# A change to a kernel

A Trainium2 kernel in raw Bass. Each change is traced through the code before it is run; then its result is given, and at the end why.

## The inputs

From the reference program:

~~~python
D_MODEL = 1024
BATCH = 1
SEQ = 256
DEPTH = 2
DEC_BATCH = 8
DEC_SEQ = 1
PAST_LEN = 2048
PAGE_SIZE = 128
MLA_HEADS = 4
QK_NOPE = 64
QK_ROPE = 32
QK_HEAD = QK_NOPE + QK_ROPE
V_HEAD = 128
Q_RANK = 384
KV_RANK = 256
ROPE_THETA = 10000.0
GLA_HEADS = 4
GLA_DK = 32
GLA_DV = 64
GLA_GATE_RANK = 16
GLA_TAU = 16.0
GLA_CHUNK = 64
POOL_WINDOWS = (2, 4, 8, 16)
POOL_GROUP = 64
POOL_WIDTH = POOL_GROUP * len(POOL_WINDOWS)
POOL_BUF = max(POOL_WINDOWS) - 1
MLA_OUT = MLA_HEADS * V_HEAD
GLA_OUT = GLA_HEADS * GLA_DV
D_MIX = MLA_OUT + GLA_OUT + POOL_WIDTH
IN_SIZES = (Q_RANK, KV_RANK, QK_ROPE, GLA_HEADS * GLA_DK, GLA_HEADS * GLA_DK, GLA_HEADS * GLA_DV, GLA_GATE_RANK, GLA_OUT, POOL_WIDTH)
D_IN = sum(IN_SIZES)
N_MEM = 256
XA_HEADS = 4
XA_HEAD = D_MODEL // XA_HEADS
D_FF = 4 * D_MODEL
Q_BLOCK = 128
EPS = 1e-6
kernel_name = 'hybrid_mla_gla_pool_decoder_step'
~~~

The reference program's inputs, by name, type and shape:

~~~text
x_prompt: float32 [1, 256, 1024]
x_sample: float32 [8, 1, 1024]
mem_prompt: float32 [1, 256, 1024]
cache_mla_latent: float32 [160, 2, 128, 256]
cache_mla_krope: float32 [160, 2, 128, 32]
state_gla: float32 [8, 2, 4, 32, 64]
state_pool: float32 [8, 2, 15, 256]
cache_mem_k: float32 [8, 2, 256, 4, 256]
cache_mem_v: float32 [8, 2, 256, 4, 256]
page_table: int32 [8, 16]
norm_mix: float32 [2, 1024]
w_in: float32 [2, 1024, 1712]
g_q_lat: float32 [2, 384]
w_uq: float32 [2, 384, 4, 96]
g_kv_lat: float32 [2, 256]
w_uk: float32 [2, 256, 4, 64]
w_uv: float32 [2, 256, 4, 128]
g_qk_q: float32 [2, 96]
g_qk_k: float32 [2, 96]
w_gate_up: float32 [2, 16, 128]
b_gate: float32 [2, 128]
g_gla_out: float32 [2, 64]
w_pool: float32 [2, 4, 64, 64]
pool_scale: float32 [2, 256]
w_out: float32 [2, 1024, 1024]
norm_xa: float32 [2, 1024]
norm_mem: float32 [2, 1024]
w_xq: float32 [2, 1024, 1024]
w_xk: float32 [2, 1024, 1024]
w_xv: float32 [2, 1024, 1024]
g_xq: float32 [2, 256]
g_xk: float32 [2, 256]
w_xo: float32 [2, 1024, 1024]
norm_mlp: float32 [2, 1024]
w_ff1: float32 [2, 1024, 4096]
w_ff2: float32 [2, 4096, 1024]
~~~

## The kernel

This version passes the check below. Parts that the changes do not touch are left out, as marked.

~~~python
import concourse.bass as bass
from concourse import mybir
from contextlib import ExitStack
FP32, F32R = mybir.dt.float32, mybir.dt.float32r
ALU = mybir.AluOpType
ACT = mybir.ActivationFunctionType
AXX = mybir.AxisListType.X
DEPTH, D, P = 2, 1024, 128
KD = D // P
TP, B = 256, 8
T = TP + B
H = 4
NOPE, ROPE = 64, 32
QK = NOPE + ROPE
PG, PAGES = 128, 16
# ... lines 16 to 22 left out
UNIT = 2048
# ... lines 24 to 30 left out
CQ, CKV, KR, GQ, GK, GV, GLOW, GR, UU, NZ = 0, 3, 5, 6, 7, 8, 5, 10, 12, 14
IN_TILES = NZ // 2
G_MIX, G_XA, G_MLP, G_MEM, G_QL, G_KV, G_Q, G_K, G_KR4, B_GATE, G_GLA, G_POOL, G_XQ, G_XK, NG = \
    0, 8, 16, 24, 32, 35, 37, 38, 39, 40, 41, 42, 44, 46, 48
M_UQ, M_UK, M_UV, M_UKT, M_GATE, M_POOL, NMAT = 0, 1152, 1664, 2688, 3712, 3840, 4096
# ... lines 36 to 56 left out
SIGNALS = dict(
# ... lines 58 to 60 left out
    gate_soft=0, gate_exp=0, soft_exp=0, dec_exp=0, x_exp=0, xs_exp=0,
# ... lines 62 to 65 left out
    gate_in=0, gate_la=0, gate_dec=0, qbd_ready=0, att_ready=0, gvs_ready=0, gst_ready=0, gla_state=0, gla_raw=0, mix_side=0,
# ... lines 67 to 79 left out
def decoder(nc, units, xt, memt, pages, table, gains, mats, consts, gstate, pstate, pstate_nat,
            o_y, o_lat, o_kr, o_glap, o_glas, o_u, o_pool, o_mk, o_mv, gvs):
    ctx = ExitStack()
    with ctx:
# ... lines 84 to 94 left out
        sq, sq_r = twin("sq", [P, KD, T])
# ... lines 96 to 101 left out
        mat = sb("mat", [P, NMAT])
        con = sb("con", [P, NC])
        gall = sb("gall", [P, DEPTH, NG])
        gain = sb("gain", [P, NG])
        ones = sb("ones", [P, P])
        latT, latT_r = twin("latT", [P, PAGES, 256])
        big, big_r = twin("big", [P, 2 * PAGES * 288])
# ... lines 109 to 131 left out
        sprod = sb("sprod", [QK, H, B])
        gqk = sb("gqk", [P, 4])
        ptab = sb("ptab", [1, B * PAGES], mybir.dt.int32)
        nmx = sb("nmx", [P, H, 2])
        psum_p = sb("psum_p", [P, H, 2])
        bl = sb("bl", [P, 4])
# ... lines 138 to 143 left out
        def within(t, at, *shape):
            names = "abc"[:len(shape)]
            n = 1
            for k in shape:
                n *= k
            v = t[:, at:at + n]
            return v.rearrange(f"p ({' '.join(names)}) -> p {' '.join(names)}", **dict(zip(names, shape)))
        sq_f, qkA_f, qkB_f, xg_f, mix_f, z_f = (v[:, :, :].rearrange("p k t -> p (k t)") for v in (sq, qkA, qkB, xg, mix, z))
        latT_f = latT[:, :, :].rearrange("p g c -> p (g c)")
        lat = within(big, 0, 2, PAGES, 288)
        ring_f = ring[:, :, :].rearrange("p s n -> p (s n)")
        raw, normed, att, gvn, S, kendn, vb, qbd = (within(ring_f, 0, 6, TP), within(ring_f, 1536, 6, TP), within(ring_f, 3072, 4, 256),
                                                    within(ring_f, 4096, 4, 256), within(ring_f, 5120, 4, 256),
                                                    within(ring_f, 6144, 4, P), within(ring_f, 6656, B, 64), within(ring_f, 7168, 4, TP))
        pT = within(ring_f, 0, 4, 384)
        pooled, gst = within(y, 2 * T, 2, T), within(tmp, 2 * T, B, 64)
        kmT, vm = within(latT_f, 0, 8, NM), within(latT_f, 2048, 2, D)
        kraw = within(qkA_f, 0, 8, NM)
        vp = within(m, 0, 2, 512)
        o4 = within(qkB_f, 1024, 256)
        krQ = within(qkA_f, 1216, PAGES, ROPE)
        ssm = tmp[:, 512:512 + NM]
        sS, squares = within(xg_f, 0, 4, 384), within(xg_f, 0, 6, TP)
        psq = [qkA_f[:, 0:512], qkA_f[:, 512:1024], qkB_f[:, 1536:2048]]
        krS, krC = within(qkB_f, 0, 4, PG), within(qkB_f, 512, 4, PG)
        wa, wb = within(mix_f, 0, 2, 400), within(mix_f, 4 * T, 2, 400)
# ... lines 170 to 172 left out
        of_sample = tuple(m[:, c:c + 64] for c in (592, 528, 656))
        of_decode = tuple(qkA_f[:, c:c + 64] for c in (1088, 1024, 1152))
        s_sq5 = of_sample[2][:, 0:5 * B].rearrange("p (k b) -> p k b", b=B)
        s_raw, s_sq, s_norm, s_cos, s_rot = (within(m, c, 2, H * B)[0:QK] for c in (720, 784, 848, 912, 976))
        q_sin, q_swap = s_raw[:, 0, :], s_raw[:, 1, :]
        xS, xP = within(qkA_f, 0, 4, 2, NM), within(sq_f, 0, 4, 2, NM)
        hot = within(xg_f, 0, 2, B * H, B * H)
        hot_diag = [within(xg_f, 0, 2, (B * H) ** 2)[:, :, 32 * h::P + 1] for h in range(H)]
        xsS, xsP, xsO = m[:, 0:NM], y[:, 0:NM], tmp[:, 0:NM]
        mg = xg
        L_BC, L_EB, L_ENB, L_EKE, L_QD, L_KD, L_KE, L_A = range(8)
        L_SOFT = L_KE
        ident, swap, swap4, b64, rep = (con[:, c:c + P] for c in (C_ID, C_SWAP, C_SWAP4, C_B64, C_REP))
        hm = con[:, C_HM:C_HM + 4]
        band = [con[:, C_BAND + 96 - 32 * h:C_BAND + 224 - 32 * h] for h in range(H)]
        pick = [ident[:, 32 * h:32 * h + 1].broadcast_to([P, P]) for h in range(H)]
        turns = con[:, C_COS:C_COS + 2 * T].rearrange("p (n t) -> p n t", n=2)
        cosP, sinP = turns[:, 0, 0:TP], turns[:, 1, 0:TP]
        cos_s, sin_s = turns[0:QK, 0, TP:TP + 1], turns[0:QK, 1, TP:TP + 1]
        gates = sq
        w_uq = within(mat, M_UQ, 3, H, QK)
        w_uk, w_uv, w_ukt, w_pool = (within(mat, c, n, k) for c, n, k in
                                     ((M_UK, 2, 256), (M_UV, 2, 512), (M_UKT, 4, 256), (M_POOL, 2, P)))
        latT_rf, qkB_rf, sq_rf = (v[:, :, :].rearrange("p k t -> p (k t)") for v in (latT_r, qkB_r, sq_r))
        hi_mix = [within(big_r, UNIT * s, UNIT) for s in range(SLOTS)]
        wide = [within(big, UNIT * s, UNIT) for s in range(SLOTS)]
        wide_v = wide[0:2] + [within(mat, UNIT * s, UNIT) for s in range(2)]
        hi_mk = [within(sq_rf, 0, UNIT), hi_mix[1], within(latT_rf, 0, UNIT), within(latT_rf, UNIT, UNIT)]
        z_rf = z_r.rearrange("p k t -> p (k t)")
        mix_rf = mix_r.rearrange("p k t -> p (k t)")
        hi_a, hi_b = within(qkB_rf, 0, UNIT), within(mix_rf, 0, UNIT)
        hi_in = [within(latT_rf, 0, UNIT), within(latT_rf, UNIT, UNIT), hi_a, hi_b]
        hi_xq = [hi_mix[0], hi_mix[1], hi_a, hi_b]
        hi_xo = [within(latT_rf, 0, UNIT), within(z_rf, 0, UNIT), hi_mix[0], hi_mix[1]]
        hi_in2 = [within(big_r, 4608, UNIT), within(sq_rf, 0, UNIT), hi_a, hi_b]
        hi_mlp = [within(latT_rf, 0, UNIT), within(latT_rf, UNIT, UNIT), within(qkB_rf, 0, UNIT), within(sq_rf, 0, UNIT)]
        hi_x, hi_out, hi_mem = qkA_r, qkB_r, z_r[:, 0:KD, 0:NM]
        mg_r = xg_r[:, :, 0:NM]
        hi_ff, lo_ff = within(big_r, 0, 32, T), area_r
        hid = within(y, 0, 4, T)
        sems = {name: sem(name) for name in SIGNALS}
        dve_step, act_step, pool_step = sem("dve_step"), sem("act_own"), sem("pool_step")
        unit_in = [sem(f"unit_in{s}") for s in range(SLOTS)]
        wide_in = [sem(f"wide_in{s}") for s in range(SLOTS)]
        mat_in = [sem(f"mat_in{s}") for s in range(2)]
        lt_in = [sem(f"lt_in{g}") for g in range(4)]
        lat_in = [sem(f"lat_in{s}") for s in range(2)]
        half_in, x_in = sem("half_in"), [sem(f"x_in{a}") for a in range(2)]
# ... lines 221 to 223 left out
        passed = {e: sem(f"passed_{e}") for e in ("pool", "sp", "pe", "dve", "act")}
        stored, copied, gvs_out, gvs_in, tab_in = (sem(n) for n in ("stored", "copied", "gvs_out", "gvs_in", "tab_in"))
        block = ctx.enter_context(nc.Block())
        def page_numbers(engine, first):
            return nc.values_load_multi_w_load_instructions(
                ptab[0:1, bass.ds(first, PAGES)], engines=(engine,), min_val=0, max_val=pages.shape[0] // DEPTH - 1,
                skip_runtime_bounds_check_because="a page's number names a page of the pool, and the DMA checks its bounds itself")[1]
        @block.sync
        def _(sp):
            at = Counts(sems, SIGNALS)
            for l in range(DEPTH):
                def load_units(n, first, slot=0):
                    for i in range(n):
                        s = (slot + i) % SLOTS
                        sp.wait_ge(sems["unit_used"], at["unit_used"].free())
                        sp.dma_start(ring[:, s, :], units[bass.ds(l * UNITS + first + i, 1), :, :]
                                     .rearrange("a p n -> p (a n)")).then_inc(unit_in[s], 16)
                def load_memory(part, first):
                    for b in range(B - 2) if part else KEYS_LOADED:
# ... lines 243 to 245 left out
                        if part:
                            sp.wait_ge(sems["wide_used"], at["wide_used"].next())
                        sp.dma_start(wide[b - SLOTS], units[bass.ds(l * UNITS + first + b, 1), :, :]
                                     .rearrange("a p n -> p (a n)")).then_inc(wide_in[b - SLOTS], 16)
                if l == 0:
                    at["unit_used"].free()
                    first = units[0:1, :, :].rearrange("a p n -> p (a n)")
                    sp.dma_start(ring[:, 0, 0:HALF], first[:, 0:HALF]).then_inc(half_in, 16)
                    for a in range(2):
                        sp.dma_start(xT[:, 4 * a:4 * a + 4, :], xt[:, 4 * a:4 * a + 4, :]).then_inc(x_in[a], 16)
                    sp.dma_start(ring[:, 0, HALF:UNIT], first[:, HALF:UNIT]).then_inc(unit_in[0], 16)
                    load_units(IN_TILES - 1, 1, 1)
                else:
                    load_units(IN_TILES, 0)
                sp.wait_ge(sems["unit_used"], at["unit_used"].free())
                sp.sem_inc(unit_in[IN_TILES % SLOTS], 16)
                sp.wait_ge(tab_in, 16)
                sp.sem_inc(passed["sp"], 1)
                for b in range(B):
                    at_page = page_numbers(mybir.EngineType.SP, b * PAGES)
                    for pg in range(PAGES):
                        src = pages[bass.ds(at_page[pg] * DEPTH + l, 1), :, :].rearrange("a p n -> p (a n)")
                        if pg % 2 == 0:
                            sp.wait_ge(sems["pair_ready"], at["pair_ready"].free())
                        sp.dma_start(latT[:, pg, :], src[:, 0:256]).then_inc(lt_in[pg // 4], 16)
                        if b == B - 1 and pg == 7:
                            sp.wait_ge(sems["soft_t"], l + 1)
                            sp.dma_start(mg[:, :, 0:NM], memt).then_inc(mg_in, 16)
# ... lines 274 to 279 stand in the diff
                for s in (2, 3):
                    sp.dma_start(wide_v[s], units[bass.ds(l * UNITS + before_xk + U_XK + SLOTS + s, 1), :, :]
                                 .rearrange("a p n -> p (a n)")).then_inc(mat_in[s - 2], 16)
                load_memory(1, before_xk + U_XK)
                load_units(U_XO + U_FF1 + U_FF2, before_xk + U_XK + U_XV)
                at["wide_used"].next(SLOTS + 2)
            sp.wait_ge(sems["x_new"], 3 * DEPTH + 1)
            sp.dma_start(o_y, xT[:, :, :]).then_inc(y_out, 16)
            sp.wait_ge(y_out, 16)
        @block.gpsimd
        def _(pool):
            at = Counts(sems, SIGNALS)
            steps = [0]
            def wait_ge(semaphore, value):
                pool.wait_ge(semaphore, value)
                pool.sem_inc(passed["pool"], 1)
            def step(ins):
                ins.then_inc(pool_step, 1)
                steps[0] += 1
                wait_ge(pool_step, at_step(steps[0]))
            at_step = lambda n: n
            step(pool.memset(ones[:, :], 1.0))
# ... lines 302 to 309 left out
            for l in range(DEPTH):
                steps[0] = 0
                at_step = lambda n: STEP0 + l * POOL_STEPS + n
                def load(at_page, s, pgs):
                    for pg in pgs:
                        pool.dma_start(lat[:, s, pg, :], pages[bass.ds(at_page[pg] * DEPTH + l, 1), :, 256:544]
                                       .rearrange("a p n -> p (a n)")).then_inc(lat_in[s], 16)
                wait_ge(sems["x_new"], 3 * l + 1)
                pool.dma_start(mat[:, :], mats[bass.ds(l, 1), :, :].rearrange("a p n -> p (a n)")).then_inc(layer_in, 16)
# ... lines 319 to 326 left out
                wait_ge(sems["z_ready"], NZ * l + 8)
                load(at_page, 0, range(PAGES))
                wait_ge(sems["gvs_ready"], l + 1)
                pool.dma_start(gvs, gvs_n).then_inc(gvs_out, 16)
                wait_ge(sems["z_ready"], NZ * l + NZ)
# ... lines 332 to 354 left out
                pool.sem_inc(sems["pooled_ready"], 1)
# ... lines 356 to 367 left out
                pool.sem_inc(sems["km_sum"], 1)
                for h in range(H - 1):
                    wait_ge(sems["xq_sq"], H * l + h + 1)
                    step(pool.tensor_tensor(sq[:, 2 * h, :], sq[:, 2 * h, :], sq[:, 2 * h + 1, :], ALU.add))
                    pool.sem_inc(sems["xq_sum"], 1)
# ... lines 373 to 375 left out
        def _(act):
# ... lines 377 to 382 left out
            def step(ins):
                ins.then_inc(act_step, 1)
                act.wait_ge(act_step, own.next())
# ... lines 386 to 389 left out
            def d_power(of, rows, cols):
                act.wait_ge(sems["d_moment"], at["d_moment"].next())
                out, mean = of[0][0:rows, 0:cols], of[1][0:rows, 0:cols]
                step(f(out, mean, ACT.Ln))
                f(out, out, ACT.Exp, scale=-0.5).then_inc(sems["d_root"], 1)
            def split_units(n, his):
                for _ in range(n):
# ... lines 397 to 399 left out
                    f(his[s], ring[:, s, :], ACT.Copy).then_inc(sems["unit_hi"], 1)
            def split_operand(hi, x, g=None):
                for k in range(KD):
                    kw = {} if g is None else dict(scale=gain[:, g + k:g + k + 1])
                    f(hi[:, k, :], x[:, k, :], ACT.Copy, **kw).then_inc(sems["op_hi"], 1)
            def x_high(k, g):
                act.wait_ge(sems["x_part"], at["x_part"].free())
                f(hi_x[:, k, :], xT[:, k, :], ACT.Copy, scale=gain[:, g + k:g + k + 1]).then_inc(sems["op_hi"], 1)
# ... lines 408 to 414 left out
            act.sem_inc(sems["pair_sq"], 2)
            for l in range(DEPTH):
                if l == 0:
                    act.wait_ge(half_in, 16)
                    f(hi_in[0][:, 0:HALF], ring[:, 0, 0:HALF], ACT.Copy).then_inc(sems["half_hi"], 1)
# ... lines 420 to 426 left out
                    f(hi_in[0][:, HALF:UNIT], ring[:, 0, HALF:UNIT], ACT.Copy).then_inc(sems["unit_hi"], 1)
                    split_units(1, hi_in)
                    for k in range(KD):
                        x_square(k)
                    split_units(1, hi_in)
                power(P, T)
                split_units(2 if l else 1, hi_in)
                split_units(2, hi_in2)
                act.wait_ge(sems["z_ready"], NZ * l + 5)
                f(s_sq5, z[:, 0:5, TP:T], ACT.Square).then_inc(sems["s_lat_sq"], 1)
                split_units(1, hi_in2)
                d_power(of_sample, P, 2 * B)
# ... lines 439 to 450 stand in the diff
                for c in range(4):
                    f(gates[:, L_EKE, 64 * c:64 * c + 64], gates[:, L_BC, 64 * c:64 * c + 64], ACT.Exp, bias=bl[:, c:c + 1], scale=-1 / 16)
                f(ea[:, :], gates[:, L_A, TP:T], ACT.Exp, scale=1 / 16).then_inc(sems["gate_exp"], 1)
                act.wait_ge(sems["z_ready"], NZ * l + NZ)
                f(squares[:, 0:5, :], z[:, 0:5, 0:TP], ACT.Square).then_inc(sems["lat_sq"], 1)
                def fill(b, n):
                    if b == 0 and n == 0:
                        act.wait_ge(sems["gate_dec"], l + 1)
                        for h in range(H):
                            last = f(qbd[:, h, :], gates[:, L_QD, 0:TP], ACT.Copy, scale=hm[:, h:h + 1])
                        last.then_inc(sems["qbd_ready"], 1)
# ... lines 462 to 464 left out
                    elif part == 4:
                        act.wait_ge(sems["lat_ready"], l + 1)
                        act.dma_start(o_lat[bass.ds(l, 1), :, :, :].rearrange("a p c t -> (a p) c t"), z[:, CKV:CKV + 2, :]).then_inc(stored, 16)
                        act.dma_start(o_kr[bass.ds(l, 1), :, :].rearrange("a p t -> (a p) t"), z[NOPE:QK, KR, :]).then_inc(stored, 16)
                        act.dma_start(o_u[bass.ds(l, 1), :, :, :].rearrange("a p c t -> (a p) c t"), z[:, UU:UU + 2, :]).then_inc(stored, 16)
                    elif part == 10:
                        act.wait_ge(sems["gla_raw"], l + 1)
                        f(sq[:, 0:2, :], z[:, GV:GV + 2, :], ACT.Square).then_inc(sems["gla_sq"], 1)
# ... lines 473 to 482 left out
                    elif part == 31:
                        act.wait_ge(sems["soft_in"], l + 1)
                        for h in range(H):
                            for a, (c0, c1) in enumerate(((0, P), (P, 384))):
                                last = f(sS[:, h, c0:c1], sS[:, h, c0:c1], ACT.Exp, bias=nmx[:, h, a:a + 1],
                                         scale=QK ** -0.5, accum_out=psum_p[:, h, a:a + 1])
                        last.then_inc(sems["soft_exp"], 1)
                def keys(b, mem=False):
                    for pair in range(PAGES // 2):
# ... lines 492 to 497 left out
                        if b and pair == 1:
                            d_power(of_decode, P, 64)
                        if b and pair == 3:
                            exp(b - 1)
                        if mem and pair == 2:
                            act.wait_ge(mg_in, 16 * (l + 1))
                            act.wait_ge(stored, 16 * (STORES * l + 5))
                            act.sem_inc(passed["act"], 1)
                            if l == 0:
                                f(sq[:, :, 0:NM], mg[:, :, 0:NM], ACT.Square).then_inc(sems["mem_sq"], 1)
                        if mem and pair in (2, 3, 4):
                            for k in ((0, 1, 2), (3, 4), (5, 6, 7))[pair - 2]:
                                f(hi_mem[:, k, :], mg[:, k, 0:NM], ACT.Copy, scale=gain[:, G_MEM + k:G_MEM + k + 1]).then_inc(sems["op_hi"], 1)
# ... lines 511 to 519 left out
                        if pair == 3:
                            if b == 0:
                                act.wait_ge(gvs_out, 16 * (l + 1))
                            act.wait_ge(lat_in[b % 2], 16 * PAGES * (l * (B // 2) + b // 2 + 1))
# ... lines 524 to 526 left out
                def exp(b):
                    act.wait_ge(sems["dec_in"], at["dec_in"].next())
                    f(p_new[:, H * b:H * b + H], scw[:, PAGES, :], ACT.Exp, scale=QK ** -0.5)
                    f(pr[:, :, PR0:PR0 + H], scw[:, 0:PAGES, :], ACT.Exp, scale=QK ** -0.5).then_inc(sems["dec_exp"], 1)
# ... lines 531 to 613 left out
        def _(dve):
# ... lines 615 to 617 left out
            def step(ins):
                ins.then_inc(dve_step, 1)
                dve.wait_ge(dve_step, own.next())
            def wait(name):
                dve.wait_ge(sems[name], at[name].next())
            def tell(name):
                dve.sem_inc(sems[name], 1)
            def tile():
                wait("tile_ready")
                return ps[:, at["tile_ready"].slot, :]
            def freed(ins):
                ins.then_inc(sems["tile_free"], 1)
                dve.wait_ge(sems["tile_free"], at["tile_free"].next())
# ... lines 631 to 644 left out
            def split_unit(his):
                wait("unit_hi")
                s = at["unit_hi"].slot
                v.tensor_tensor(ring_r[:, s, :], ring[:, s, :], his[s].bitcast(FP32), ALU.subtract).then_inc(sems["unit_lo"], 1)
# ... lines 649 to 657 left out
            def x_low(k, g):
                wait("op_hi")
                v.scalar_tensor_tensor(xg_r[:, k, :], xT[:, k, :], gain[:, g + k:g + k + 1], hi_x[:, k, :].bitcast(FP32),
                                       ALU.mult, ALU.subtract).then_inc(sems["op_lo"], 1)
            def x_sum(k):
                wait("x_sq")
                if k:
                    step(v.tensor_tensor(rB[:, :], x_sqs[0] if k == 1 else rB[:, :], x_sqs[k % 4], ALU.add))
                    dve.sem_inc(sems["sq_used"], 2 if k == 1 else 1)
# ... lines 667 to 689 left out
            def gains_of(layer):
                step(v.tensor_copy(gain[:, :], gall[:, bass.ds(layer, 1), :].rearrange("p a n -> p (a n)")))
# ... lines 692 to 698 left out
            dve.sem_inc(sems["tile_free"], 4)
            dve.sem_inc(sems["pair_sc"], 2)
            dve.sem_inc(sems["pair_sum"], 3)
            dve.sem_inc(sems["lat_used"], 2)
            dve.sem_inc(sems["x_new"], 1)
            dve.sem_inc(sems["x_part"], 8)
            dve.sem_inc(sems["sq_used"], 4)
            for l in range(DEPTH):
                if l == 0:
                    gains_of(0)
                    wait("half_hi")
                    v.tensor_tensor(ring_r[:, 0, 0:HALF], ring[:, 0, 0:HALF], hi_in[0][:, 0:HALF].bitcast(FP32),
                                    ALU.subtract).then_inc(sems["half_lo"], 1)
# ... lines 712 to 714 left out
                    v.tensor_tensor(ring_r[:, 0, HALF:UNIT], ring[:, 0, HALF:UNIT], hi_in[0][:, HALF:UNIT].bitcast(FP32),
                                    ALU.subtract).then_inc(sems["unit_lo"], 1)
                    split_unit(hi_in)
                    for k in range(KD):
                        x_sum(k)
                    split_unit(hi_in)
# ... lines 721 to 727 left out
                for i in range(NZ):
                    if i % 2 == 0 and i // 2 < IN_TILES - 2 and (l or i):
                        split_unit(hi_in if i < 4 else hi_in2)
                    freed(v.tensor_tensor(z[:, i, :], tile()[:, 0:T], rB[:, :], ALU.mult))
                    tell("z_ready")
                    if i == 5 and l == 0:
                        dve.wait_ge(con_in, 16)
                        freed(v.tensor_copy(turns[:, :, 0:TP], tile().rearrange("p (n t) -> p n t", n=2)))
                        step(v.tensor_reduce(sel[:, :], ident.rearrange("p (q r) -> p r q", q=4), AXX, ALU.add))
                    elif i == 7:
                        t = tile()
                        step(v.tensor_scalar(of_sample[1][:, 0:B], t[:, 0:B], 1 / 384, EPS, ALU.mult, ALU.add))
                        step(v.tensor_scalar(of_sample[1][:, B:2 * B], t[:, B:2 * B], 1 / 256, EPS, ALU.mult, ALU.add))
                        tell("d_moment")
                        freed(v.tensor_copy(gqk[:, :], t[:, 16:20]))
                    elif i == 8:
                        d_newton(of_sample, P, 2 * B)
                        for k in range(5):
                            c0 = 0 if k < 3 else B
                            step(v.scalar_tensor_tensor(z[:, k, TP:T], z[:, k, TP:T], gain[:, G_QL + k:G_QL + k + 1],
                                                        of_sample[0][:, c0:c0 + B], ALU.mult, ALU.mult))
                        tell("s_lat")
                    elif i == 9:
                        dve.wait_ge(layer_in, 64 * (l + 1))
                        for s in range(2):
                            step(v.tensor_copy(wuq_b[:, s, :, 0:256], w_uk))
                        step(v.tensor_copy(s_raw[NOPE:QK, 1, :].rearrange("p (h b) -> p h b", b=B),
                                           z[NOPE:QK, KR, TP:T].unsqueeze(1).broadcast_to([ROPE, H, B])))
                        t = tile()
# ... lines 757 to 768 stand in the diff
                                                        of_sample[0][0:QK, 32 * j:32 * j + 32], ALU.mult, ALU.mult))
# ... lines 770 to 783 stand in the diff
                        step(v.tensor_scalar(qg[:, :, :], s_rot[0:NOPE, 0, :].rearrange("p (h b) -> p h b", b=B),
                                             gain[0:NOPE, G_K:G_K + 1], None, ALU.mult))
                        step(v.tensor_tensor(sprod[:, :, :], s_rot[:, 0, :].rearrange("p (h b) -> p h b", b=B),
                                             s_rot[:, 1, :].rearrange("p (h b) -> p h b", b=B), ALU.mult))
                        tell("s_ready")
                        freed(v.tensor_copy(gvs_n, tile()[0:B, 0:256]))
                        tell("gvs_ready")
                at["unit_hi"].skip()
                freed(v.tensor_copy(qt[:, :, :, :], tile()[:, 0:64].rearrange("p (c h b) -> p c b h", c=2, h=H)))
                key_queries(0)
                key_queries(1)
# ... lines 795 to 805 left out
                eye = ident[0:B, 0:B].unsqueeze(2).broadcast_to([B, B, H])
                step(v.tensor_tensor(snew[0:B, :, :], t[0:B, 0:32].rearrange("p (h b) -> p b h", h=H), eye, ALU.mult))
                step(v.tensor_scalar(tmp[0:B, 0:B], ident[0:B, 0:B], -1.0, -NEG, ALU.add, ALU.mult))
# ... lines 809 to 811 left out
                step(v.tensor_tensor(gates[:, L_KE, 0:TP], z[:, GK, 0:TP], gates[:, L_EKE, 0:TP], ALU.mult))
                step(v.scalar_tensor_tensor(gates[:, L_QD, 0:TP], z[:, GQ, 0:TP], 32 ** -0.5, gates[:, L_EB, 0:TP], ALU.mult, ALU.mult))
                step(v.tensor_tensor(gates[:, L_KD, 0:TP], z[:, GK, 0:TP], gates[:, L_ENB, 0:TP], ALU.mult))
                tell("gate_dec")
                def state(cs):
                    t = tile()
                    bm = con[:, C_BM:C_BM + 256]
                    for c in cs:
# ... lines 820 to 822 left out
                        elif c % 2:
                            freed(v.scalar_tensor_tensor(S[:, c, :], S[:, c - 1, :], gates[:, L_EB, 64 * c + 63:64 * c + 64], upd, ALU.mult, ALU.add))
                        else:
                            step(v.scalar_tensor_tensor(S[:, c, :], S[:, c - 1, :], gates[:, L_EB, 64 * c + 63:64 * c + 64], upd, ALU.mult, ALU.add))
# ... lines 827 to 832 left out
                def fill(b, n):
# ... lines 834 to 849 left out
                    elif part == 4:
                        local(1)
                        tell("att_ready")
                        for k in range(5):
                            c0 = 0 if k < 3 else TP
                            step(v.scalar_tensor_tensor(z[:, k, 0:TP], z[:, k, 0:TP], gain[:, G_QL + k:G_QL + k + 1], y[:, c0:c0 + TP],
# ... lines 856 to 956 left out
                def scores(b):
# ... lines 958 to 964 left out
                    dve.wait_ge(sems["pair_sc"], at["pair_sc"].next(PAGES // 2))
# ... lines 966 to 991 left out
                def mem_low(ks):
                    for k in ks:
                        wait("op_hi")
                        v.scalar_tensor_tensor(mg_r[:, k, :], mg[:, k, 0:NM], gain[:, G_MEM + k:G_MEM + k + 1], hi_mem[:, k, :].bitcast(FP32),
                                               ALU.mult, ALU.subtract).then_inc(sems["op_lo"], 1)
# ... lines 997 to 1041 left out
                for b in range(B):
                    if b == last:
                        dve.wait_ge(stored, 16 * (STORES * l + 5))
                        dve.sem_inc(passed["dve"], 1)
# ... lines 1046 to 1131 left out
                def low_part(k, c0, c1):
                    wait("op_hi")
                    v.tensor_tensor(mix_r[:, k, c0:c1], mix[:, k, c0:c1], hi_out[:, k, c0:c1].bitcast(FP32),
                                    ALU.subtract).then_inc(sems["op_lo"], 1)
# ... lines 1136 to 1169 left out
                v.tensor_tensor(mix_r[:, :, TP:T], mix[:, :, TP:T], hi_out[:, :, TP:T].bitcast(FP32), ALU.subtract).then_inc(sems["op_lo"], 1)
# ... lines 1171 to 1182 left out
                dve.sem_inc(passed["dve"], 1)
                def low(t):
                    wait("ff_hi")
                    v.tensor_tensor(lo_ff[:, t, :], hid[:, t % 4, :], hi_ff[:, t, :].bitcast(FP32),
                                    ALU.subtract).then_inc(sems["ff_done"], 1)
# ... lines 1188 to 1196 left out
                for k in range(KD):
                    for _ in range(2 if k < 6 else 1):
                        split_unit(hi_mlp)
                    if k == KD - 1 and l < DEPTH - 1:
                        split_unit(hi_in)
                        split_unit(hi_in)
# ... lines 1203 to 1213 left out
        def _(pe):
            at = Counts(sems, SIGNALS)
            mm = nc.tensor.matmul
            def wait(name):
                pe.wait_ge(sems[name], at[name].next())
            def bank():
                pe.wait_ge(sems["tile_free"], at["tile_free"].free())
                return ps[:, at["tile_free"].slot, :]
            owed = []
            def settle():
                while owed:
                    n, name = owed.pop()
                    pe.wait_ge(sems["tile_ready"], n)
                    pe.sem_inc(sems[name], 1)
            def ready(ins, unit=False, of="unit_used"):
                ins.then_inc(sems["tile_ready"], 1)
                settle()
                n = at["tile_ready"].next()
                if unit:
                    owed.append((n, of))
# ... lines 1234 to 1247 left out
            def split_unit(his, pattern, low="unit_lo", **dims):
# ... lines 1249 to 1251 left out
                return [v.rearrange(pattern, **dims) for v in (his[s], ring_r[:, s, :])]
            def split_product(out, a, b, operand_new=False, first=True, last=True):
                for k in range(KD):
# ... lines 1255 to 1257 left out
                    for n, (i, j) in enumerate(((0, 0), (0, 1), (1, 0))):
                        ins = mm(out, a(i, k), b(j, k), start=first and k + n == 0, stop=last and k == KD - 1 and n == 2)
# ... lines 1260 to 1262 left out
            def product(out, pairs):
                for i, (a, b) in enumerate(pairs):
                    ins = mm(out, a, b, start=i == 0, stop=i == len(pairs) - 1)
                return ins
            def head_sums(cols):
                return product(ps[:, 5, 0:cols], [(band[h], sq[:, 2 * h, 0:cols]) for h in range(H)])
            def head_roots(cols):
                wait("head_root")
                for h in range(H):
                    ready(product(bank()[:, 0:cols], [(pick[h], y[:, 0:cols])]))
# ... lines 1273 to 1279 stand in the diff
                    u = split_unit(his if i < SLOTS or late is None else late, "p (a k n) -> p a k n",
                                   "half_lo" if by_half else "unit_lo", a=2, k=KD)
# ... lines 1282 to 1287 stand in the diff
                    if between:
                        between(i)
            pe.wait_ge(pool_step, 1)
            pe.sem_inc(sems["unit_used"], SLOTS)
            pe.sem_inc(sems["pair_ready"], PAGES // 2)
            for l in range(DEPTH):
                def sample(i):
                    if i == 2 and l == 0:
                        pe.wait_ge(con_in, 16)
                        ready(mm(bank(), rep[0:QK, :], turns[0:QK, :, 0:TP], start=True, stop=True))
                    elif i == 3:
                        wait("s_lat_sq")
                        t = bank()
                        product(t[:, 0:B], [(ones[:, :], s_sq5[:, k, :]) for k in range(3)])
                        product(t[:, B:2 * B], [(ones[:, :], s_sq5[:, k, :]) for k in range(3, 5)])
                        for j in range(2):
                            mm(t[64 * j:64 * j + 64, 16:18], ident[:, 0:NOPE], gain[:, G_Q:G_Q + 2], start=True, stop=True)
                        ready(mm(t[:, 18:20], rep[0:QK, :], gain[0:QK, G_Q:G_Q + 2], start=True, stop=True))
                    elif i == 4:
                        pe.wait_ge(layer_in, 64 * (l + 1))
                        wait("s_lat")
                        t = bank()
                        pe.sem_inc(passed["pe"], 1)
                        for h in range(H):
                            product(t[0:QK, B * h:B * h + B], [(w_uq[:, c, h, :], z[:, CQ + c, TP:T]) for c in range(3)])
                        for h in range(H):
# ... lines 1314 to 1333 stand in the diff
                t = bank()
                for c in range(2):
                    for h in range(H):
                        o = (c * H + h) * B
                        ins = mm(t[:, o:o + B], w_ukt[0:NOPE, h, P * c:P * c + P], qg[:, h, :], start=True, stop=True)
                ready(ins)
                t = bank()
                mm(t[:, 0:32], rep[0:QK, :], s_rot[:, 0, :], start=True, stop=True)
                ready(mm(t[:, 32:64], rep[0:QK, :], q_swap, start=True, stop=True))
                t = bank()
                mm(t[0:B, 0:32], ones[0:QK, 0:B], sprod[:, :, :], start=True, stop=True)
                for c in range(2):
                    ins = nc.tensor.transpose(t[0:B, 64 + P * c:64 + P * c + P], z[:, CKV + c, TP:T], ident)
                ready(ins)
                def gla_out(gla_t, k):
                    for c in range(4):
                        o = k * TP + 64 * c
                        if c:
                            mm(gla_t[:, o:o + 64], S[:, c - 1, P * k:P * k + P], gates[:, L_QD, 64 * c:64 * c + 64], start=True, stop=True)
                        for j in range(2):
                            h = 2 * k + j
                            ins = mm(gla_t[64 * j:64 * j + 64, o:o + 64], gvn[0:64, c, 64 * h:64 * h + 64], att[0:64, c, 64 * h:64 * h + 64],
                                     start=c == 0, stop=True, skip_group_check=True)
                    return ins
                def local(a):
                    t = bank()
                    for c in range(2):
                        o = 64 * (2 * a + c)
                        ins = mm(t[0:64, 256 * c:256 * c + 256], gates[:, L_KD, o:o + 64], qbd[:, :, o:o + 64], start=True, stop=True)
                    ready(ins)
                def update(a):
                    t = bank()
                    for c in range(2):
                        ins = mm(t[:, 256 * c:256 * c + 256], kendn[0:64, 2 * a + c, :], gvn[0:64, 2 * a + c, :], start=True, stop=True)
                    ready(ins)
                halves = []
                def fill(b, n):
                    part = part_of(b, n, 0)
                    if part == 0:
                        wait("lat_sq")
                        t = bank()
                        product(t[:, 0:TP], [(ones[:, :], squares[:, k, :]) for k in range(3)])
                        ready(product(t[:, TP:2 * TP], [(ones[:, :], squares[:, k, :]) for k in range(3, 5)]))
                    elif part == 1:
                        wait("gate_dec")
                        t = bank()
                        pe.sem_inc(passed["pe"], 1)
                        for c in range(4):
                            ins = nc.tensor.transpose(t[0:64, c * P:c * P + P], gates[:, L_KE, 64 * c:64 * c + 64], ident)
                        ready(ins)
                    elif part == 2:
                        for a in range(2):
                            t = bank()
                            pe.sem_inc(passed["pe"], 1)
                            for c in range(2):
                                for k in range(2):
                                    o = c * 256 + k * P
                                    ins = nc.tensor.transpose(t[0:64, o:o + P], z[:, GV + k, (2 * a + c) * 64:(2 * a + c) * 64 + 64], ident)
# ... lines 1392 to 1512 left out
                def values(b):
                    wait("dec_exp")
                    pe.wait_ge(lat_in[b % 2], 16 * PAGES * (l * (B // 2) + b // 2 + 1))
                    t = bank()
                    pe.sem_inc(passed["pe"], 1)
# ... lines 1518 to 1540 left out
                def keys(b, mem=False):
                    wait("seq_in")
                    for n in range(PAGES // 2):
# ... lines 1544 to 1546 left out
                        if n == 5:
                            wait("kr_sq")
                            t = bank()
                            pe.sem_inc(passed["pe"], 1)
# ... lines 1551 to 1663 left out
                pe.sem_inc(passed["pe"], 1)
# ... lines 1665 to 1684 left out
                pe.sem_inc(sems["wide_used"], 1)
# ... lines 1686 to 1689 left out
                pe.sem_inc(passed["pe"], 1)
# ... lines 1691 to 1828 left out
~~~

## The check

Each version is built for the chip and then run in the instruction-level simulator with its race detector on. The run must end, and the outputs must be finite and agree with the reference within bounds. A version can fail by a data race, a semaphore race, a deadlock, NaN or inf, wrong values, a read of memory that it has not written, or a refusal by the build. The simulator fills memory that was never written with NaN and refuses most reads of bytes that still belong to an earlier tile. The race detector takes semaphore waits and drains, with what follows from them, as order. Queue order serves between TensorE's matmuls and transposes, except in the row-tile case below; on another engine it does not order a compute instruction's write after an earlier compute instruction's read, whatever the distance. It also counts as data races, when nothing orders them, two engines on one PSUM bank and 32-partition quadrant, reads included; two matmuls from different row tiles of one tiling mode into one bank and quadrant; and two Pool instructions in which different Q7 cores both read or both write the same 16 partitions, the cores being counted from each operand's start partition. A wait on an engine's compute instruction covers its earlier compute instructions. Most reads of SBUF or PSUM bytes last written under another tensor's name are refused, padding included.

## Change 1, to the kernel above

~~~diff
--- before.py
+++ after.py
@@ -274,6 +274,8 @@
                 sp.wait_ge(sems["mix_heads"], l + 1)
                 sp.wait_ge(stored, 16 * (STORES * l + 5))
                 sp.sem_inc(passed["sp"], 1)
+                sp.wait_ge(lat_in[(B - 1) % 2], 16 * PAGES * (l * (B // 2) + (B - 1) // 2 + 1))
+                sp.sem_inc(passed["sp"], 1)
                 before_xk = U_IN + U_MK + U_MV + U_OUT + U_XQ
                 load_units(before_xk - U_IN, U_IN)
                 load_memory(0, before_xk)
@@ -439,12 +441,12 @@
                 at["unit_used"].next()
                 act.wait_ge(sems["s_raw"], l + 1)
                 f(s_sq, s_raw, ACT.Square).then_inc(sems["s_sq"], 1)
-                d_power(of_sample, QK, 2 * H * B)
                 act.wait_ge(sems["gate_in"], l + 1)
                 soft = gates[:, L_SOFT, :]
                 step(f(soft, gates[:, L_A, :], ACT.Abs))
                 step(f(soft, soft, ACT.Exp, scale=-1.0))
                 f(soft, soft, ACT.Ln, bias=1.0).then_inc(sems["gate_soft"], 1)
+                d_power(of_sample, QK, 2 * H * B)
                 act.wait_ge(sems["gate_la"], l + 1)
                 f(gates[:, L_EB, 0:TP], gates[:, L_BC, 0:TP], ACT.Exp, scale=1 / 16)
                 f(gates[:, L_ENB, 0:TP], gates[:, L_BC, 0:TP], ACT.Exp, scale=-1 / 16)
@@ -757,12 +759,19 @@
                         step(v.tensor_copy(s_raw[:, 0, :], t[0:QK, 0:32]))
                         freed(v.tensor_copy(s_raw[0:NOPE, 1, :], t[0:NOPE, 32:64]))
                         tell("s_raw")
+                        freed(v.tensor_scalar(gates[:, L_A, :], tile()[:, 0:T], gain[:, B_GATE:B_GATE + 1], None, ALU.add))
+                        tell("gate_in")
+                    elif i == 10:
+                        wait("gate_soft")
+                        step(v.scalar_tensor_tensor(gates[:, L_A, :], gates[:, L_A, :], 0.0, gates[:, L_SOFT, :], ALU.min, ALU.subtract))
+                        for c in range(4):
+                            step(v.tensor_tensor_scan(gates[:, L_BC, 64 * c:64 * c + 64], ones[:, 0:64], gates[:, L_A, 64 * c:64 * c + 64],
+                                                      0.0, ALU.mult, ALU.add))
+                        step(v.tensor_scalar(bl[:, :], gates[:, L_BC, 63:256:64], 1 / 16, None, ALU.mult))
+                        tell("gate_la")
                     elif i == 11:
                         freed(v.tensor_scalar(of_sample[1][0:QK, :], tile()[0:QK, 0:64], 1 / QK, EPS, ALU.mult, ALU.add))
                         tell("d_moment")
-                        freed(v.tensor_scalar(gates[:, L_A, :], tile()[:, 0:T], gain[:, B_GATE:B_GATE + 1], None, ALU.add))
-                        tell("gate_in")
-                    elif i == 12:
                         d_newton(of_sample, QK, 64)
                         for j, g in enumerate((G_Q, G_K)):
                             step(v.scalar_tensor_tensor(s_norm[:, j, :], s_raw[:, j, :], gain[0:QK, g:g + 1],
@@ -770,14 +779,7 @@
                         tell("s_norm")
                         step(v.tensor_scalar(s_cos, s_norm, cos_s, None, ALU.mult))
                         step(v.tensor_scalar(q_sin, s_norm[:, 0, :], sin_s, None, ALU.mult))
-                        wait("gate_soft")
-                        step(v.scalar_tensor_tensor(gates[:, L_A, :], gates[:, L_A, :], 0.0, gates[:, L_SOFT, :], ALU.min, ALU.subtract))
-                        for c in range(4):
-                            step(v.tensor_tensor_scan(gates[:, L_BC, 64 * c:64 * c + 64], ones[:, 0:64], gates[:, L_A, 64 * c:64 * c + 64],
-                                                      0.0, ALU.mult, ALU.add))
-                        step(v.tensor_scalar(bl[:, :], gates[:, L_BC, 63:256:64], 1 / 16, None, ALU.mult))
-                        tell("gate_la")
-                    elif i == 13:
+                    elif i == 12:
                         t = tile()[0:QK, 0:64]
                         step(v.scalar_tensor_tensor(s_rot, t.rearrange("p (n c) -> p n c", n=2), sin_s, s_cos, ALU.mult, ALU.add))
                         freed(v.scalar_tensor_tensor(q_swap, t[:, 0:32], cos_s, q_sin, ALU.mult, ALU.subtract))
@@ -1273,7 +1275,7 @@
             def mean_x():
                 wait("ssum_ready")
                 product(ps[:, 4, 0:T], [(ones[:, :], rB[:, :])]).then_inc(sems["mean_ready"], 1)
-            def normed_projection(n_units, his, tiles_last=2, late=None, between=None, halves=False):
+            def normed_projection(n_units, his, tiles_last=2, late=None, between=None, halves=False, before_last=None):
                 for i in range(n_units):
                     tiles = tiles_last if i == n_units - 1 else 2
                     by_half = halves and i == 0
@@ -1282,6 +1284,8 @@
                     for a in range(tiles):
                         if by_half and a == 1:
                             wait("unit_lo")
+                        if before_last and (i, a) == (n_units - 1, 1):
+                            before_last()
                         ready(tiles_of(u, (hi_x, xg_r), a, T, i == 0 and a == 0), a == tiles - 1)
                         if (i, a) == ((1, 0) if halves else (0, 0)):
                             mean_x()
@@ -1314,20 +1318,20 @@
                             ins = product(t[0:NOPE, 32 + B * h:32 + B * h + B],
                                           [(w_uk[:, c, h * NOPE:h * NOPE + NOPE], z[:, CKV + c, TP:T]) for c in range(2)])
                         ready(ins)
+                        pe.wait_ge(sems["z_ready"], NZ * l + 6)
+                        ready(product(bank()[:, 0:T], [(mat[0:16, M_GATE:M_GATE + P], z[0:16, GLOW, :])]))
                     elif i == 5:
                         wait("s_sq")
                         ready(mm(bank()[0:QK, 0:64], ones[0:QK, 0:QK], s_sq, start=True, stop=True))
-                        pe.wait_ge(sems["z_ready"], NZ * l + 6)
-                        ready(product(bank()[:, 0:T], [(mat[0:16, M_GATE:M_GATE + P], z[0:16, GLOW, :])]))
-                    elif i == 6:
-                        wait("s_norm")
-                        ready(mm(bank()[0:QK, 0:64], swap[0:QK, 0:QK], s_norm, start=True, stop=True))
-                        t = bank()
-                        pe.sem_inc(passed["pe"], 1)
-                        for k in range(2):
-                            ins = nc.tensor.transpose(t[0:B, k * P:k * P + P], z[:, GV + k, TP:T], ident)
-                        ready(ins)
-                normed_projection(IN_TILES, hi_in, 2, hi_in2, sample, l == 0)
+                def turn_samples():
+                    wait("s_norm")
+                    ready(mm(bank()[0:QK, 0:64], swap[0:QK, 0:QK], s_norm, start=True, stop=True))
+                    t = bank()
+                    pe.sem_inc(passed["pe"], 1)
+                    for k in range(2):
+                        ins = nc.tensor.transpose(t[0:B, k * P:k * P + P], z[:, GV + k, TP:T], ident)
+                    ready(ins)
+                normed_projection(IN_TILES, hi_in, 2, hi_in2, sample, l == 0, turn_samples)
                 owed.append((at["tile_ready"].next(0), "unit_used"))
                 at["unit_used"].next()
                 wait("s_ready")
~~~

### Trace

1. Hunks in order.
 - SP: a new wait on `lat_in[1]` for `16 * PAGES * (l * 4 + 4)` plus a `passed["sp"]` increment, before the later unit loads and `load_memory`.
 - ACT: `d_power(of_sample, QK, 2 * H * B)` moves below the softplus chain; touches `d_moment`, `d_root`, `gate_in`, `gate_soft`.
 - DVE: the write of `gates[:, L_A, :]` moves from i=11 to i=9; the scan into `L_BC` and `bl` from i=12 to i=10; head norm from i=12 to i=11; rotation and `gvs_n` from i=13 to i=12.
 - PE `normed_projection`: new `before_last`, called before tile a=1 of unit 6.
 - PE `sample`: the gate matmul moves from `sample(5)` to `sample(4)`; `sample(6)` becomes `turn_samples`.

2. SP wait. `(B - 1) % 2` is 1 and `(B - 1) // 2 + 1` is 4: layer 0 waits for 1024, layer 1 for 2048. Each odd sample's 16 page loads add 256, and four odd samples a layer give 1024. ACT and PE use the same formula for b=7. SP already stands behind `mix_heads` here, and the printed loads of Pool are not issued by SP. The remaining Pool waits for slot 1 are among the lines left out. The count itself agrees.

3. Does the tile order of PE still match DVE's? PE after the change: z0..z7 with the turns tile (l=0, after z5) and the moment tile (after z7); z8, z9, sample tile, gate tile; z10, z11, `s_sq` tile; z12, swap tile, transposes; z13. DVE: i=9 takes z9, the sample tile, then `tile()` for the gate; i=10 takes z10; i=11 takes z11 and the 1/QK moment; i=12 takes z12, the rotation tile, then `gvs_n`; i=13 takes z13. The sequences match one for one.

4. Is there a cycle? PE waits `z_ready >= NZ * l + 6` in `sample(4)`; z5 (`GLOW` = 5) is told well before. ACT waits `s_raw`, then `gate_in` (told at i=9), gives `gate_soft`, then waits `d_moment` (i=11). DVE waits `gate_soft` at i=10, before `d_moment`, which is ACT's new order. PE holds z13 until `s_norm`, told at i=11, which needs z11 and the `s_sq` tile from PE, and `d_root` from ACT; both tiles precede it on PE. The unit splits on DVE end at i=8 (`i // 2 < IN_TILES - 2`), so unit 6 is split by then. No cycle shows.

5. Owed release. Unit 6's `owed` entry was settled by `sample(6)`; now no `ready` follows z13 inside the projection, so two entries sit in `owed`. `while owed` pops both at the next `ready`, each adding one. The total of `unit_used` is unchanged. SP's wait for the eighth unit needs only earlier units, so the delay blocks nothing printed.

6. What bytes do the moved gate writes cover? `gates = sq`, with `sq` of shape [P, 8, 264]. Flat columns: `L_BC` = 0 is 0..263; `L_SOFT = L_KE` = 6 is 1584..1847; `L_A` = 7 is 1848..2111. Who else holds those bytes? `hi_in2 = [within(big_r, 4608, UNIT), within(sq_rf, 0, UNIT), hi_a, hi_b]`: entry 1 is `sq_r` columns 0..2047, and `sq, sq_r = twin(...)`. The helper `twin` is left out; `hi.bitcast(FP32)` against `sq_r` and the pairing by one name point to two names for one buffer.

7. Which unit uses entry 1? `hi_in` and `hi_in2` have four entries for `SLOTS`. PE picks `his if i < SLOTS or late is None else late`, so units 4, 5, 6 use `hi_in2` at slots 0, 1, 2. Unit 5 has its high part in `sq_r` 0..2047. ACT writes it by `split_units(2, hi_in2)` (units 4 and 5), before `s_sq5`. PE reads it for z10 and z11, with the pattern "p (a k n)", a=2, k=8: n is 128, z10 reads columns 0..1023 and z11 reads 1024..2047.

8. Are the gate writes still after those reads? Formerly `gates[:, L_A, :]` was written at i=11, after DVE had taken z11's tile, which closes every read of unit 5. Now it is written at i=9, on the gate tile that PE issues in `sample(4)`, before unit 5's matmuls. `L_A` overlaps columns 1848..2047, which z11 reads as k=6 (1792..1919) and k=7 (1920..2047). ACT's `soft` steps at 1584..1847, started by `gate_in`, overlap z11's k=4, 5 and 6.

9. Does any wait order them? From the DVE side: `tile_ready` of the gate tile covers only PE work up to that matmul, not z11. From the PE side: unit 5 begins with a wait on `unit_lo`, given by DVE at i=6, before the write. PE's `bank()` waits: four slots rotate (`tile_free` starts at 4), and the sequence is z8, z9, sample, gate, z10, z11. z10 needs z8 freed and z11 needs z9 freed, both before DVE's write of `L_A`. PE does not wait on `gate_in` or `gate_soft` before z11. So the DVE write and the PE read of columns 1848..2047 are unordered, and so are ACT's writes. The Trainium skill's architecture page says the engines run in parallel and synchronise only through semaphores, so nothing else supplies the order.

10. Correction of scope: the scan into `L_BC` at i=10 overlaps z10's columns 0..263, but DVE takes z10's tile first, so that pair is ordered. The clash is with z11, in both layers. Where the DVE write lands first, z11 multiplies softplus data in place of weights, and the bytes would also carry the name `sq` while PE reads `sq_r`; those are consequences of the same missing order.

11. ACT's moved `d_power` uses `of_sample` in `m` and `y`-like columns, not `sq`: `m` columns 528, 592, 656. `s_raw` starts at 720. Its `d_moment` count follows the same order on both sides. Nothing more there.

12. Weighing. Tile order, semaphore counts and waits agree, and no deadlock shows. The fault is that the gate buffer occupies unit 5's high weights, and its writes were advanced past the point where PE has finished reading them. The missing order holds on every schedule, so a race detector should report it; a refused read under the other name or wrong z11 values would follow only if the write lands first. The forecast is a data race on `sq` between DVE (`L_A`, then ACT's `L_SOFT`) and PE's matmuls of z11.

Verdict before the run: it fails with a data race (chance of passing: 4 in 100).

### Result

The version failed with a data race.

~~~text
RaceCondition: Single-core race (core 0)
READ(sq_r) without proper synchronization with prior op WRITE(sq) which is Activation instruction #34, but this READ is only synchronized with Activation instructions through #30.
Prior Instruction I-6524 : ACT Activation wait:S[act_own]>=4 out=[dt.float32@sq_set+1584:[[2112, 128], [1, 264]]] in=[dt.float32@sq_set+1584:[[2112, 128], [1, 264]], 1, 1, 0] func=ActivationFunctionType.Ln  update:S[gate_soft]++1
Current Instruction I-12194 :  PE Matmult out=[dt.float32@ps_set+1536:[[4096, 128], [1, 264]]] in=[dt.float32r@qkA_r_set+1056:[[2112, 128], [1, 264]], dt.float32r@sq_r_set+1536:[[2112, 128], [1, 128]]] start_tensor_calc=False stop_tensor_calc=False tile_size=(128, 128) tile_position=(0, 0) 
~~~

## Trying a fix

Steps 8 and 9 found it. ACT's `Ln` writes `L_SOFT`, `sq` 1584 to 1847; PE's z11, k=4, reads `sq_r` 1536 to 1663 with `qkA_r` 1056, but follows ACT only through #30, not #34. Unit 5 needs its own bytes; delaying the gate would undo the change.

~~~diff
--- before.py
+++ after.py
@@ -205,5 +205,5 @@
         hi_xq = [hi_mix[0], hi_mix[1], hi_a, hi_b]
         hi_xo = [within(latT_rf, 0, UNIT), within(z_rf, 0, UNIT), hi_mix[0], hi_mix[1]]
-        hi_in2 = [within(big_r, 4608, UNIT), within(sq_rf, 0, UNIT), hi_a, hi_b]
+        hi_in2 = [within(big_r, 4608, UNIT), within(big_r, 4608 + UNIT, UNIT), hi_a, hi_b]
         hi_mlp = [within(latT_rf, 0, UNIT), within(latT_rf, UNIT, UNIT), within(qkB_rf, 0, UNIT), within(sq_rf, 0, UNIT)]
         hi_x, hi_out, hi_mem = qkA_r, qkB_r, z_r[:, 0:KD, 0:NM]
~~~

Unit 5 moves to columns 6656 to 8703 of `big_r`, behind unit 4 and inside 9216, so all gate writes lose their overlap with weights. Slot 0 of `lat` ends at 4607. Slot 1 likely loads only after `z_ready` reaches `NZ * l + NZ`, past z11. In layer 1 `hi_ff` is used up before `power`. Counts stay as they are. Left-out users of `big`, or a second fault hidden so far, are the remaining risk. Chance of passing: 82 in 100.

The patched version passed the check.

The passing run shows that this race is gone and that no second fault stood behind it. The patch cures the fault: unit 5 and the gate buffer share no bytes, and no wait or move of the change is given up. The forecast's "all gate writes lose their overlap with weights" holds for unit 5 only, as `hi_mlp` still names `sq_rf`. Slot 1's load time was guessed, since the wait before that load and other users of `big` are among the lines left out; that the new bytes are free rests on the passing run. The patched version was not run on a chip.

## Why change 1 failed

The rule is the check's: two accesses of the same bytes from different engines, at least one of them a write, must be ordered by semaphore waits or drains, or by what follows from them. The message names a read after a write because the write came first in the simulator; the order that the kernel needs is z11's read of the weights first and the gate writes after it. Before the change, DVE wrote `L_A` only after taking z11's tile, and `gate_in` passed that order on to ACT. The change writes `L_A` and tells `gate_in` at `i == 9`, before DVE takes z11's tile.

A chip could be harmed: the Trainium skill's architecture page calls unsynced concurrent access a real hazard, and z11 could multiply softplus data in place of weights (not run).

The trace in hindsight. The forecast was right. Steps 6 to 9 decided it: the `sq` overlay, z11's columns 1024..2047, and the lack of a wait for z11's reads before the gate writes. Step 8 named the reported pair, `soft` against z11's k=4.

Step 10 is false in "overlaps z10's columns 0..263": the scans write four blocks of 64, columns 0..255. It is also false in "Where the DVE write lands first, z11 multiplies softplus data": the DVE write at i=9 leaves the gate's values before softplus in `L_A`, and the softplus terms are ACT's, in `L_SOFT`. Step 11 is false in "`m` and `y`-like columns": all three slices of `of_sample` are in `m`, at 528, 592 and 656.

Step 6 rested on the left-out `twin`; the message's race between the two names bears the aliasing out. Step 2 left Pool's slot 1 waits open; the patched version keeps the SP wait. No deadlock showed there either, which agrees with steps 3 to 5.

To carry over. When a producer is moved earlier, list every other tenant of its buffer, including views under a twin name such as `sq_r`, and check that the last use of the old contents is still ordered before the first new write.
